# Early-phase constants gathered in one tile that the FFN row preparation uses again, and the weight-block sums of FFN block 1 made ahead through DRAM

A Trainium2 kernel in Tile, reviewed for correctness before it was run.

## The reference

~~~python
import jax, jax.numpy as jnp
from jax import lax
import numpy as np
D_MODEL = 1024
BATCH = 1
SEQ = 1024
DEPTH = 1
MEM_LEN = 256
HEAD_DIM = 64
NSA_HEADS = 8
NSA_GROUPS = 2
NSA_HPG = NSA_HEADS // NSA_GROUPS
NSA_WIDTH = NSA_HEADS * HEAD_DIM
KV_WIDTH = NSA_GROUPS * HEAD_DIM
CMP_BLOCK = 32
CMP_STRIDE = 16
CMP_HIDDEN = 256
SLC_BLOCK = 64
SLC_TOPK = 16
WINDOW = 512
NSA_Q_BLOCK = 64
FORCE = 1e6
CONV_WIDTH = 512
CONV_KSIZE = 31
MEM_HEADS = 4
MEM_HEAD_DIM = 128
MEM_WIDTH = MEM_HEADS * MEM_HEAD_DIM
N_BRANCH = 3
D_FF = -(-8 * D_MODEL // (3 * 256)) * 256
IN_COLS = NSA_WIDTH + 6 * KV_WIDTH + 3 * NSA_HEADS + 2 * CONV_WIDTH + MEM_WIDTH + N_BRANCH * D_MODEL
RMS_EPS = 1e-6
LN_EPS = 1e-5
kernel_name = "nsa_conformer_memxattn_gated_hybrid"
def rms_norm(x, g):
    xf = x.astype(jnp.float32)
    y = xf * lax.rsqrt(jnp.mean(xf * xf, axis=-1, keepdims=True) + RMS_EPS)
    return (y * g.astype(jnp.float32)).astype(x.dtype)
def layer_norm(x, g, b):
    xf = x.astype(jnp.float32)
    mu = jnp.mean(xf, axis=-1, keepdims=True)
    var = jnp.mean(jnp.square(xf - mu), axis=-1, keepdims=True)
    y = (xf - mu) * lax.rsqrt(var + LN_EPS) * g.astype(jnp.float32) + b.astype(jnp.float32)
    return y.astype(x.dtype)
def masked_softmax(s, mask):
    s = jnp.where(mask, s.astype(jnp.float32), -jnp.inf)
    m = jnp.max(s, axis=-1, keepdims=True)
    m = jnp.where(jnp.isfinite(m), m, 0.0)
    e = jnp.exp(s - m)
    den = jnp.sum(e, axis=-1, keepdims=True)
    return e / jnp.where(den > 0, den, 1.0)
def compress_blocks(kv, pos, w1, w2):
    b, g, s, dh = kv.shape
    chunks = kv.reshape(b, g, s // CMP_STRIDE, CMP_STRIDE, dh)
    blocks = jnp.concatenate([chunks[:, :, :-1], chunks[:, :, 1:]], axis=3)
    blocks = (blocks + pos).reshape(b, g, blocks.shape[2], CMP_BLOCK * dh)
    return jax.nn.gelu(blocks @ w1) @ w2
def nsa_attention(q, kc, vc, ks, vs, kw, vw, gate):
    b, g, hpg, s, dh = q.shape
    n_c = kc.shape[2]
    n_sel = ks.shape[2]
    topk = min(SLC_TOPK, n_sel)
    ratio = SLC_BLOCK // CMP_STRIDE
    scale = dh ** -0.5
    qb_len = NSA_Q_BLOCK
    cmp_end = jnp.arange(n_c) * CMP_STRIDE + CMP_BLOCK - 1
    sel_ids = jnp.arange(n_sel)
    bi = jnp.arange(b)[:, None, None, None]
    gi = jnp.arange(g)[None, :, None, None]
    def block(qb):
        q0 = qb * qb_len
        t = q0 + jnp.arange(qb_len)
        qq = lax.dynamic_slice_in_dim(q, q0, qb_len, axis=3) * scale
        gg = lax.dynamic_slice_in_dim(gate, q0, qb_len, axis=3)
        s_c = jnp.einsum('bghqd,bgcd->bghqc', qq, kc)
        p_c = masked_softmax(s_c, cmp_end[None, :] <= t[:, None])
        o_c = jnp.einsum('bghqc,bgcd->bghqd', p_c.astype(vc.dtype), vc)
        imp = jnp.sum(p_c, axis=2)
        imp = jnp.pad(imp, ((0, 0), (0, 0), (0, 0), (1, ratio * (n_sel + 1) - n_c - 1)))
        rows = imp.reshape(b, g, qb_len, n_sel + 1, ratio)
        imp_s = jnp.sum(rows[..., :-1, :], axis=-1) + rows[..., 1:, 0]
        cur = t // SLC_BLOCK
        forced = (sel_ids[None, :] == 0) | (sel_ids[None, :] == cur[:, None]) | (sel_ids[None, :] == cur[:, None] - 1)
        future = sel_ids[None, :] * SLC_BLOCK > t[:, None]
        imp_s = jnp.where(forced, FORCE, jnp.where(future, -FORCE, imp_s))
        _, idx = lax.top_k(imp_s, topk)
        k_g = ks[bi, gi, idx]
        v_g = vs[bi, gi, idx]
        tok = idx[..., None] * SLC_BLOCK + jnp.arange(SLC_BLOCK)
        s_s = jnp.einsum('bghqd,bgqkld->bghqkl', qq, k_g).reshape(b, g, hpg, qb_len, topk * SLC_BLOCK)
        m_s = (tok <= t[:, None, None]).reshape(b, g, 1, qb_len, topk * SLC_BLOCK)
        p_s = masked_softmax(s_s, m_s).reshape(b, g, hpg, qb_len, topk, SLC_BLOCK)
        o_s = jnp.einsum('bghqkl,bgqkld->bghqd', p_s.astype(v_g.dtype), v_g)
        kwb = lax.dynamic_slice_in_dim(kw, q0, WINDOW + qb_len, axis=2)
        vwb = lax.dynamic_slice_in_dim(vw, q0, WINDOW + qb_len, axis=2)
        pos = q0 - WINDOW + jnp.arange(WINDOW + qb_len)
        diff = t[:, None] - pos[None, :]
        m_w = (diff >= 0) & (diff < WINDOW) & (pos[None, :] >= 0)
        s_w = jnp.einsum('bghqd,bgkd->bghqk', qq, kwb)
        p_w = masked_softmax(s_w, m_w)
        o_w = jnp.einsum('bghqk,bgkd->bghqd', p_w.astype(vwb.dtype), vwb)
        return gg[..., 0:1] * o_c + gg[..., 1:2] * o_s + gg[..., 2:3] * o_w
    out = lax.map(block, jnp.arange(s // qb_len))
    out = jnp.transpose(out, (1, 0, 4, 2, 3, 5))
    return out.reshape(b, s, g * hpg * dh)
def hybrid_layer(x, mem, norm_mix, w_in, nsa_qk_norm, cmp_pos, cmp_w1, cmp_w2, w_nsa_out,
                 conv_w, conv_b, conv_ln_g, conv_ln_b, w_conv_out, norm_mem, w_mem_kv,
                 mem_qk_norm, w_mem_out, w_out, norm_ffn, w_gate, w_up, w_down):
    b, s, _ = x.shape
    xn = rms_norm(x, norm_mix)
    proj = xn @ w_in
    sizes = [NSA_WIDTH, 6 * KV_WIDTH, 3 * NSA_HEADS, 2 * CONV_WIDTH, MEM_WIDTH, N_BRANCH * D_MODEL]
    points = [int(p) for p in np.cumsum(sizes)[:-1]]
    q_nsa, kv_nsa, g_nsa, conv_in, q_mem, g_merge = jnp.split(proj, points, axis=-1)
    def heads(t_, n):
        return jnp.transpose(t_.reshape(b, s, n, HEAD_DIM), (0, 2, 1, 3))
    q = rms_norm(heads(q_nsa, NSA_HEADS), nsa_qk_norm[0]).reshape(b, NSA_GROUPS, NSA_HPG, s, HEAD_DIM)
    k_c, v_c, k_s, v_s, k_w, v_w = [heads(t_, NSA_GROUPS) for t_ in jnp.split(kv_nsa, 6, axis=-1)]
    kc = rms_norm(compress_blocks(k_c, cmp_pos[0], cmp_w1[0], cmp_w2[0]), nsa_qk_norm[1])
    vc = compress_blocks(v_c, cmp_pos[1], cmp_w1[1], cmp_w2[1])
    n_sel = s // SLC_BLOCK
    ks = rms_norm(k_s, nsa_qk_norm[2]).reshape(b, NSA_GROUPS, n_sel, SLC_BLOCK, HEAD_DIM)
    vs = v_s.reshape(b, NSA_GROUPS, n_sel, SLC_BLOCK, HEAD_DIM)
    pad = ((0, 0), (0, 0), (WINDOW, 0), (0, 0))
    kw = jnp.pad(rms_norm(k_w, nsa_qk_norm[3]), pad)
    vw = jnp.pad(v_w, pad)
    gate = jnp.transpose(jax.nn.sigmoid(g_nsa).reshape(b, s, NSA_GROUPS, NSA_HPG, 3), (0, 2, 3, 1, 4))
    o_nsa = nsa_attention(q, kc, vc, ks, vs, kw, vw, gate)
    br_nsa = o_nsa @ w_nsa_out
    a, ag = jnp.split(conv_in, 2, axis=-1)
    u = a * jax.nn.sigmoid(ag)
    u = jnp.pad(u, ((0, 0), (CONV_KSIZE - 1, 0), (0, 0)))
    u = lax.conv_general_dilated(u, conv_w, (1,), 'VALID', dimension_numbers=('NWC', 'WIO', 'NWC'),
                                 feature_group_count=CONV_WIDTH) + conv_b
    u = jax.nn.silu(layer_norm(u, conv_ln_g, conv_ln_b))
    br_conv = u @ w_conv_out
    qm = rms_norm(q_mem.reshape(b, s, MEM_HEADS, MEM_HEAD_DIM), mem_qk_norm[0])
    kvm = rms_norm(mem, norm_mem) @ w_mem_kv
    km, vm = jnp.split(kvm, 2, axis=-1)
    km = rms_norm(km.reshape(b, -1, MEM_HEADS, MEM_HEAD_DIM), mem_qk_norm[1])
    vm = vm.reshape(b, -1, MEM_HEADS, MEM_HEAD_DIM)
    s_m = jnp.einsum('bshd,bmhd->bhsm', qm, km).astype(jnp.float32) * (MEM_HEAD_DIM ** -0.5)
    p_m = jax.nn.softmax(s_m, axis=-1)
    o_m = jnp.einsum('bhsm,bmhd->bshd', p_m.astype(vm.dtype), vm).reshape(b, s, MEM_WIDTH)
    br_mem = o_m @ w_mem_out
    gm = jax.nn.sigmoid(g_merge).reshape(b, s, N_BRANCH, D_MODEL)
    merged = gm[:, :, 0] * br_nsa + gm[:, :, 1] * br_conv + gm[:, :, 2] * br_mem
    h = x + merged @ w_out
    hn = rms_norm(h, norm_ffn)
    return h + (jax.nn.silu(hn @ w_gate) * (hn @ w_up)) @ w_down
def setup_inputs(seed: int = 0) -> dict:
    key = jax.random.key(seed)
    k = jax.random.split(key, 24)
    f32 = jnp.float32
    L = DEPTH
    def nrm(kk, shape, fan_in):
        return jax.random.normal(kk, shape, f32) * (fan_in ** -0.5)
    def gain(kk, shape):
        return 1.0 + 0.02 * jax.random.normal(kk, shape, f32)
    def small(kk, shape):
        return 0.01 * jax.random.normal(kk, shape, f32)
    return {
        "x": jax.random.normal(k[0], (BATCH, SEQ, D_MODEL), f32),
        "mem": jax.random.normal(k[1], (BATCH, MEM_LEN, D_MODEL), f32),
        "norm_mix": gain(k[2], (L, D_MODEL)),
        "w_in": nrm(k[3], (L, D_MODEL, IN_COLS), D_MODEL),
        "nsa_qk_norm": gain(k[4], (L, 4, HEAD_DIM)),
        "cmp_pos": 2.0 * small(k[5], (L, 2, CMP_BLOCK, HEAD_DIM)),
        "cmp_w1": nrm(k[6], (L, 2, CMP_BLOCK * HEAD_DIM, CMP_HIDDEN), CMP_BLOCK * HEAD_DIM),
        "cmp_w2": nrm(k[7], (L, 2, CMP_HIDDEN, HEAD_DIM), CMP_HIDDEN),
        "w_nsa_out": nrm(k[8], (L, NSA_WIDTH, D_MODEL), NSA_WIDTH),
        "conv_w": nrm(k[9], (L, CONV_KSIZE, 1, CONV_WIDTH), CONV_KSIZE),
        "conv_b": small(k[10], (L, CONV_WIDTH)),
        "conv_ln_g": gain(k[11], (L, CONV_WIDTH)),
        "conv_ln_b": small(k[12], (L, CONV_WIDTH)),
        "w_conv_out": nrm(k[13], (L, CONV_WIDTH, D_MODEL), CONV_WIDTH),
        "norm_mem": gain(k[14], (L, D_MODEL)),
        "w_mem_kv": nrm(k[15], (L, D_MODEL, 2 * MEM_WIDTH), D_MODEL),
        "mem_qk_norm": gain(k[16], (L, 2, MEM_HEAD_DIM)),
        "w_mem_out": nrm(k[17], (L, MEM_WIDTH, D_MODEL), MEM_WIDTH),
        "w_out": nrm(k[18], (L, D_MODEL, D_MODEL), D_MODEL),
        "norm_ffn": gain(k[19], (L, D_MODEL)),
        "w_gate": nrm(k[20], (L, D_MODEL, D_FF), D_MODEL),
        "w_up": nrm(k[21], (L, D_MODEL, D_FF), D_MODEL),
        "w_down": nrm(k[22], (L, D_FF, D_MODEL), D_FF),
    }
def reference(x, mem, norm_mix, w_in, nsa_qk_norm, cmp_pos, cmp_w1, cmp_w2, w_nsa_out,
              conv_w, conv_b, conv_ln_g, conv_ln_b, w_conv_out, norm_mem, w_mem_kv,
              mem_qk_norm, w_mem_out, w_out, norm_ffn, w_gate, w_up, w_down):
    h = x
    for l in range(DEPTH):
        h = hybrid_layer(h, mem, norm_mix[l], w_in[l], nsa_qk_norm[l], cmp_pos[l], cmp_w1[l], cmp_w2[l],
                         w_nsa_out[l], conv_w[l], conv_b[l], conv_ln_g[l], conv_ln_b[l], w_conv_out[l],
                         norm_mem[l], w_mem_kv[l], mem_qk_norm[l], w_mem_out[l], w_out[l], norm_ffn[l],
                         w_gate[l], w_up[l], w_down[l])
    return h
_drawn_inputs = setup_inputs
def setup_inputs(seed=0):
    import zlib
    import numpy as np
    out = dict(_drawn_inputs(seed))
    spreads = {}
    factors = {'norm_mix': 6.408,
     'nsa_qk_norm': 8.0,
     'cmp_pos': 31.723,
     'conv_b': 39.999,
     'conv_ln_g': 32.906,
     'conv_ln_b': 182.206,
     'norm_mem': 8.0,
     'mem_qk_norm': 8.0,
     'norm_ffn': 14.336}
    for name, (base, spread) in spreads.items():
        noise = np.random.default_rng([zlib.crc32(name.encode()), seed]).standard_normal(out[name].shape)
        drawn = base * np.exp(spread * noise) if base else spread * noise
        out[name] = __import__('jax').numpy.asarray(drawn.astype(out[name].dtype))
    for name, factor in factors.items():
        out[name] = (out[name] * factor).astype(out[name].dtype)
    return out
~~~

## The kernel before

This version passed the check below.

Parts that the change does not touch are left out, as marked.

~~~python
from contextlib import ExitStack
import concourse.bass as bass
import concourse.tile as tile
from concourse import mybir
from concourse.masks import make_identity
from concourse._compat import with_exitstack
F32 = mybir.dt.float32
F32R = mybir.dt.float32r
BF16 = mybir.dt.bfloat16
AF = mybir.ActivationFunctionType
OP = mybir.AluOpType
AX = mybir.AxisListType
PSUM = bass.MemoryType.PSUM
DRAM = bass.MemoryType.DRAM
P = 128
S = 1024
D = 1024
NT = S // P
KT = D // P
FF = 2816
MEM = 256
NEG = -1.0e30
BIG = 3.0e38
RMS_EPS = 1e-6
LN_EPS = 1e-5
C_Q, C_KC, C_VC, C_KV, C_G, C_A, C_AG, C_QM, C_GM = 0, 512, 640, 768, 1280, 1304, 1816, 2328, 2840
TAPS = 31
FILL, TAP = 2000000, 1000000
ORDER = mybir.DependencyInfo(mybir.DependencyClass.NoSync, mybir.DependencyReason.DATA)
N_EARLY = 12
WB, SPREAD = 6, 84
TAP_LEAD = 12
N_MAIN, N_W, N_F = 16, 3, 2
@with_exitstack
def hybrid_layer_kernel(
    ctx: ExitStack, tc, x, mem, norm_mix, w_in, nsa_qk_norm, cmp_pos, cmp_w1, cmp_w2, w_nsa_out,
    conv_w, conv_b, conv_ln_g, conv_ln_b, w_conv_out, norm_mem, w_mem_kv, mem_qk_norm, w_mem_out,
    w_out, norm_ffn, w_gate, w_up, w_down, out,
):
    nc = tc.nc
    x, mem, out = x[0], mem[0], out[0]
    w_in, w_mem_kv, w_out = w_in[0], w_mem_kv[0], w_out[0]
    w_gate, w_up, w_down = w_gate[0], w_up[0], w_down[0]
    cp = ctx.enter_context(tc.tile_pool(name="consts", bufs=1))
    slabs = ctx.enter_context(tc.tile_pool(name="slabs", bufs=N_MAIN))
    wsp = ctx.enter_context(tc.tile_pool(name="wsp", bufs=N_W))
    wfp = ctx.enter_context(tc.tile_pool(name="wfp", bufs=N_F))
    stage = ctx.enter_context(tc.tile_pool(name="stage", bufs=2))
    t4p = ctx.enter_context(tc.tile_pool(name="t4p", bufs=4))
    t2p = ctx.enter_context(tc.tile_pool(name="t2p", bufs=6))
    fstp = ctx.enter_context(tc.tile_pool(name="fstp", bufs=1))
    fzp = ctx.enter_context(tc.tile_pool(name="fzp", bufs=2))
    smp = ctx.enter_context(tc.tile_pool(name="smp", bufs=12))
    cnt = [3, 2, 2]
    psp = [ctx.enter_context(tc.tile_pool(name=f"psp{i}", bufs=c, space=PSUM)) for i, c in enumerate(cnt)]
    pfp = ctx.enter_context(tc.tile_pool(name="pfp", bufs=8 - sum(cnt), space=PSUM))
    drp = ctx.enter_context(tc.tile_pool(name="drp", bufs=1, space=DRAM))
# ... lines 58 to 61 left out
    def slab(shape, dt=F32R):
        return slabs.tile([P] + shape, dt, tag="slab", name=nm("slab"))
    def wslab(shape, dt=F32R):
        return wsp.tile([P] + shape, dt, tag="wsl", name=nm("wsl"))
    def fslab(shape, dt=F32R):
        return wfp.tile([P] + shape, dt, tag="fsl", name=nm("fsl"))
# ... lines 68 to 71 left out
    def t4(shape, dt=F32):
        return t4p.tile([P] + shape, dt, tag="t4", name=nm("t4"))
    def t2(shape, dt=F32, p=P):
        return t2p.tile([p] + shape, dt, tag="t2", name=nm("t2"))
    def small(n):
        if n > 8:
            return smp.tile([P, n], F32, tag="smw", name=nm("smw"), bufs=3)
        return smp.tile([P, n], F32, tag="sm", name=nm("sm"))
    order = [i for j in range(max(cnt)) for i, c in enumerate(cnt) if j < c]
    def bank(shape, dt=F32, p=P, at=None):
        if at is None:
            turn[1] += 1
            at = order[turn[1] % len(order)]
        return psp[at].tile([p] + shape, dt, tag=f"ps{at}", name=nm("ps"))
    def fbank(shape, dt=F32, p=P):
        return pfp.tile([p] + shape, dt, tag="pf", name=nm("pf"))
# ... lines 88 to 91 left out
    def const(shape, dt, name, p=P):
        return cp.tile([p] + shape, dt, tag=name, name=name)
    class low:
# ... lines 95 to 99 left out
        def __exit__(self, *a):
            tc.cur_priority = self.was
    def sub(eng, o, a, b):
        eng.tensor_tensor(o, a, b, op=OP.subtract)
    def split(hi, lo, src, eng=None):
# ... lines 105 to 123 left out
        mm(o, ah, bl, False, False)
        mm(o, al, bh, False, stop)
        return first
    warm = small(1)
    nc.vector.memset(warm, 1.0)
    nc.scalar.activation(warm, warm, AF.Sqrt)
    eye = t2([P])
    make_identity(nc, eye)
    identr = const([P], F32R, "identr")
    nc.vector.tensor_copy(identr, eye)
    ident = identr.bitcast(F32)
    ones = const([P], F32, "ones")
    nc.vector.memset(ones, 1.0 / 512)
    strip = const([768], BF16, "strip")
    nc.gpsimd.memset(strip, 0.0)
    nc.gpsimd.affine_select(strip[:, :P], strip[:, :P], pattern=[[1, P]], base=0, channel_multiplier=-1,
                            compare_op=OP.is_gt, fill=NEG)
    nc.gpsimd.affine_select(strip[:, 640:], strip[:, 640:], pattern=[[-1, P]], base=0, channel_multiplier=1,
                            compare_op=OP.is_ge, fill=NEG)
    cmask = const([NT, 64], BF16, "cmask")
    nc.gpsimd.memset(cmask, 0.0)
    nc.gpsimd.affine_select(cmask, cmask, pattern=[[P, NT], [-16, 64]], base=-31, channel_multiplier=1,
                            compare_op=OP.is_ge, fill=NEG)
    rowok = const([1], F32, "rowok")
    nc.gpsimd.memset(rowok, 1.0)
    nc.gpsimd.affine_select(rowok, rowok, pattern=[[0, 1]], base=-31, channel_multiplier=1,
                            compare_op=OP.is_ge, fill=0.0)
    gn = const([4, 64], F32, "gn")
    gm = const([2, P], F32, "gm")
    cw = const([4, TAPS + 3], F32, "cw")
    pos = const([2, 16], F32, "pos")
    w2s = const([2, 2, 64], F32, "w2s")
    gsb = const([NT, 24], F32, "gsb")
    rqm = const([NT, 4], F32, "rqm")
    rqn = const([NT, 8], F32, "rqn")
    klast = const([2, P], F32R, "klast")
    vcmp = const([2, P], F32R, "vcmp")
    pd = drp.tile([2, 4, 2, 4, 32, 4, P], F32, tag="pd", name="pd")
    zd = drp.tile([3, KT, P, S], F32, tag="zd", name="zd")
    ud = drp.tile([4, P, S], F32, tag="ud", name="ud")
    od = drp.tile([4, P, S], F32, tag="od", name="od")
    md = drp.tile([4, P, 2, S], F32, tag="md", name="md")
    qraw = drp.tile([2, NT, P, 512], F32, tag="qraw", name="qraw")
    qt_m = drp.tile([NT, 4, 32, 4, P], F32, tag="qt_m", name="qt_m")
    qt_n = drp.tile([NT, 2, 2, 32, 4, P], F32, tag="qt_n", name="qt_n")
    gcol = const([2 * KT], F32, "gcol")
    def follow(m, i, why):
        tc.add_manual_dep(m.ins, i.name, ORDER, reason=why)
    his = []
    def norm_row(v, after=None):
        ss = small(1)
        m = nc.scalar.activation(t2([D], BF16), v, AF.Square, accum_out=ss)
        if after is not None:
            follow(m, after, "squares between casts")
        r = recip_rms(ss, D, RMS_EPS, 1)
        nc.vector.tensor_scalar(v, v, r, None, op0=OP.mult)
    def turn_pair(src, g0, dests, after=None):
        for kp in range(4):
            b = turned_pair([src[:, tt, :] for tt in range(2)], kp, after)
            hi, lo = dests(kp)
            for kk in range(2):
                g = gcol[:, g0 + 2 * kp + kk:g0 + 2 * kp + kk + 1]
# ... lines 186 to 197 left out
    XN = [[None] * 4 for _ in range(2)]
# ... lines 199 to 215 left out
    def unit(src, shape, alloc=wslab, eng=None, load=False, after=None):
        if alloc is fslab:
            st = fstp.tile([P] + shape, F32, tag="fst", name=nm("fst"))
        else:
            st = stage.tile([P] + shape, F32, tag="st", name=nm("st"))
# ... lines 221 to 249 left out
    def wide_unit(w, c0, u, alloc=wslab):
        st = stage.tile([P, 2, 512], F32, tag="st", name=nm("st"))
        nc.sync.dma_start(st, wide_rows(w, c0, u))
        if alloc is t4:
            w_ = (t4([2, 512], F32R), t4([2, 512], F32R))
        else:
            w_ = alloc([2, 2, 512])
# ... lines 257 to 275 left out
    def queries(ws, t, j, stat):
        h = stat.shape[2]
        ps = wide_proj(ws, t)
        raw, sq = t2([512]), t2([h, 512 // h])
        m = nc.scalar.copy(raw, ps)
        if j == 0:
            follow(m, roots[-1], "behind the next rows' roots")
        nc.sync.dma_start(qraw[j, t], raw)
        nc.scalar.activation(sq, ps.rearrange("p (h d) -> p h d", h=h), AF.Square)
        nc.vector.tensor_reduce(stat[:, t, :], sq, axis=AX.X, op=OP.add)
    def stat_rms(stat):
        nc.scalar.activation(stat, stat, AF.Sqrt, scale=stat.shape[2] / 512.0, bias=RMS_EPS)
        nc.vector.reciprocal(stat, stat)
    def square_queries(j, t, stat, after=None):
        h = stat.shape[2]
        raw, sq = t2([512]), t2([512])
        nc.sync.dma_start(raw, qraw[j, t])
        v = raw.rearrange("p (h d) -> p h d", h=h)
        m = nc.gpsimd.tensor_tensor(v, v, stat[:, t, :, None].to_broadcast([P, h, 512 // h]), op=OP.mult)
        if after is not None:
            follow(m, after, "scaled behind the memory values' parts")
        if j == 0:
            nc.vector.transpose(sq.rearrange("p (c h s) -> p h c s", c=4, h=4),
                                raw.rearrange("p (h c s) -> p h c s", h=4, c=4))
            o = qt_m[t].rearrange("c r a x -> r c a x")
        else:
            for g in range(2):
                nc.vector.transpose(sq.rearrange("p (g c h s) -> p g h c s", g=2, c=2, h=4)[:, g],
                                    raw.rearrange("p (g h c s) -> p g h c s", g=2, h=4, c=2)[:, g])
            o = qt_n[t].rearrange("g c r a x -> r (g c) a x")
        for a in range(4):
            nc.sync.dma_start(o[:, :, a], sq[32 * a:32 * a + 32].rearrange("p (c x) -> p c x", c=4))
    def heads_norm(v, qn):
# ... lines 309 to 311 left out
        ss = small(a * h)
        nc.vector.tensor_reduce(ss, sq.rearrange("p a h d -> p (a h) d"), axis=AX.X, op=OP.add)
        r = recip_rms(ss, d, RMS_EPS, a * h)
        rb = r.rearrange("p (a h) -> p a h", a=a)[:, :, :, None].to_broadcast([P, a, h, d])
# ... lines 316 to 328 left out
    ws = [wide_unit(w_in, C_QM, u, alloc=slab) for u in range(2)]
    raw_w = [t4([2, 512]) for _ in range(2)]
    for u in range(2):
        nc.sync.dma_start(raw_w[u], wide_rows(w_in, C_QM, 2 + u))
    xin += [rows2(x, tp * 256) for tp in range(1, 4)]
    nc.sync.dma_start(gm, mem_qk_norm.to_broadcast([P, 2, P]))
    nc.gpsimd.tensor_tensor(gm[:, 1, :], gm[:, 1, :], gm[:, 0, :], op=OP.mult)
    rows_x(0)
    turn_x(0)
# ... lines 338 to 343 left out
    rows_x(1)
    for t in range(NT):
        queries(ws, t, 0, rqm)
        if t % 2 == 0 and t < NT - 2:
            turn_x(t // 2 + 1)
            if t // 2 + 2 < 4:
                rows_x(t // 2 + 2)
    stat_rms(rqm)
    nc.sync.dma_start(gn, nsa_qk_norm.to_broadcast([P, 4, 64]))
    nc.vector.tensor_tensor(gn[:, 1:4, :], gn[:, 1:4, :], gn[:, 0, None, :].to_broadcast([P, 3, 64]), op=OP.mult)
    rows = t2([512], p=TAPS + 3)
    nc.sync.dma_start(rows[0:TAPS, :], conv_w[0, :, 0, :])
# ... lines 356 to 367 left out
    nc.vector.tensor_copy(pos, b)
    nc.sync.dma_start(w2s, cmp_w2[0].rearrange("s (j p) d -> p s j d", p=P))
    tw = drp.tile([4, 2, P, 2, 512], F32, tag="tw", name="tw")
    def out_rows(kh, dh, u):
        return wide_rows(w_out, dh * 512, 2 * kh + u)
    def weight_sums():
        for u in range(2):
            b11, b12, b22, b21 = (t4([2, 512]) for _ in range(4))
            for b_, kh, dh in ((b11, 0, 0), (b12, 0, 1), (b22, 1, 1), (b21, 1, 0)):
                follow(nc.sync.dma_start(b_, out_rows(kh, dh, u)), products[-1][0], "behind the queries' products")
            sub(nc.vector, b11, b12, b11)
            sub(nc.vector, b12, b22, b12)
            sub(nc.vector, b22, b22, b11)
            sub(nc.vector, b21, b21, b22)
            for i, b_ in enumerate((b11, b22, b12, b21)):
                nc.sync.dma_start(tw[i, u], b_)
    U, taps, first_tap = [], [], None
    def tap(ct, s):
        u, acc = U[ct][:, 0], U[ct][:, 1]
        if s == 0:
            return nc.vector.tensor_scalar(acc, u, cw[:, ct, 30:31], cw[:, ct, 31:32], op0=OP.mult, op1=OP.add)
        return nc.vector.scalar_tensor_tensor(acc[:, s:], u[:, :S - s], cw[:, ct, 30 - s:31 - s], acc[:, s:],
                                              op0=OP.mult, op1=OP.add)
    for ct in range(4):
        wag = col_unit(w_in, C_AG + ct * P)
# ... lines 393 to 407 left out
    st = stage.tile([P, KT, 24], F32, tag="st", name=nm("st"))
# ... lines 409 to 411 left out
    split(wg[:, :, 0:24], wg[:, :, 32:56], st)
    gT = t4([S])
    for half in range(2):
        c = slice(half * 512, (half + 1) * 512)
# ... lines 416 to 419 left out
        nc.scalar.copy(gT[:24, c], ps[32:56])
        nc.vector.tensor_tensor(gT[:24, c], ps[:24], gT[:24, c], op=OP.add)
        nc.scalar.activation(gT[:24, c], gT[:24, c], AF.Sigmoid)
    b = bank([NT, 24])
    for t in range(NT):
        nc.tensor.transpose(b[:, t, :], gT[:24, t * P:(t + 1) * P], ident[:24, :24])
    nc.vector.tensor_copy(gsb, b)
    def compress_in(kind, c0):
        w = col_unit(w_in, c0)
        raw = t4([2, 512])
        for half in range(2):
            ps = chan_proj(w, half)
            for g in range(2):
                for par in range(2):
                    o = raw[par * 64:(par + 1) * 64, g, half * 256:(half + 1) * 256]
                    i = ps[g * 64:(g + 1) * 64, par::2]
                    nc.scalar.copy(o, i)
        rv = raw.rearrange("p g (i m) -> p m g i", m=8)
        AB = slab([2, 8, 2, 64], F32)
        A, B = AB[:, 0], AB[:, 1]
        nc.vector.tensor_tensor(A, rv, pos[:, kind, 0:8, None, None].to_broadcast([P, 8, 2, 64]), op=OP.add)
        nc.gpsimd.memset(B[:, :, :, 63:64], 0.0)
        for g in range(2):
            nc.vector.tensor_tensor(B[:, :, g, 0:63], rv[:, :, g, 1:64],
                                    pos[:, kind, 8:16, None].to_broadcast([P, 8, 63]), op=OP.add)
        return A, B
    def compress(kind, A, B):
# ... lines 447 to 458 left out
    def compress_out(kind, hT, after=None):
        o = bank([64])
        for j in range(2):
            m = mm(o, hT[:, j, :], w2s[:, kind, j, :], j == 0, j == 1)
            if after is not None:
                follow(m, after, "second layer behind products")
# ... lines 465 to 490 left out
    MN = [slab([2, 4, 256]) for _ in range(2)]
# ... lines 492 to 494 left out
    KM = slab([2, 4, 256])
    VM = slab([2, 2, 512])
# ... lines 497 to 519 left out
    def mem_queries(raw):
        QM = t4([2, 2, 2, 4, 32], F32R)
# ... lines 522 to 550 left out
    def mem_squares(hp, tp, pm):
        T_ = t4([2, 4, 2, 2, 32])
# ... lines 553 to 558 left out
    def mem_load(hp, tp):
        PT = slab([2, 2, 4, 2, 2, 32])
# ... lines 561 to 585 left out
    def mem_attention(ws):
        raws, PT = [mem_qload(0), mem_qload(1)], {}
        QM = mem_queries(raws.pop(0))
        for u in range(8):
# ... lines 590 to 592 left out
            if u < 7:
                QM = mem_queries(raws.pop(0))
# ... lines 595 to 608 left out
    KSW = [slab([2, S]) for _ in range(2)]
# ... lines 610 to 614 left out
    VSW = [slab([NT, 2, P]) for _ in range(2)]
# ... lines 616 to 641 left out
    with low(TAP):
        along = products[first_tap:]
        total, run, j = sum(n for _, n in along), 0, 0
        for m, n in along:
            while j < len(taps) and run * (len(taps) + TAP_LEAD) >= j * total:
                tc.add_manual_dep(tap(*taps[j]).ins, m.name, ORDER, reason="taps along the projections")
# ... lines 648 to 659 left out
    wd = drp.tile([2 * NT, 20, 32, 4, P], F32, tag="wd", name="wd")
# ... lines 661 to 681 left out
    def turn_q(i, g):
        QT = stage.tile([P, 2, 4, 4, 32], F32R, tag="st", name=nm("qt"))
        split(QT[:, 0], QT[:, 1], QN[(i, g)].rearrange("p a h s -> p h a s"), nc.gpsimd)
        QS[(i, g)] = QT.rearrange("p l h a s -> p l h (a s)")
    def scores(i, g, br, hp):
# ... lines 687 to 689 left out
        QT = QS[(i, g)]
# ... lines 691 to 777 left out
    def window_parts(i, g, j0):
# ... lines 779 to 781 left out
        if j0 == 0 and nb > 4:
            WF[(i, g)] = t4([2, 4, 4, 32], F32R)
            square_load(WF[(i, g)][:, 0:1], i, g, 4)
        n = min(2, nb - j0)
        if j0 == 4:
            lo, hi = WF[(i, g)][:, 0:1], WF[(i, g)][:, 1:2]
        else:
            lo, hi = WT[(i, g)][:, j0:j0 + n], t4([2, 4, 4, 32], F32R)[:, :n]
        m, _ = split(hi, lo, lo.bitcast(F32), nc.gpsimd)
        follow(m, exps[-1], "parts behind the last exponential")
        wcasts.append(m.ins)
        WP[(i, g, j0)] = (hi, lo)
    def window_products(i, g, j0):
# ... lines 795 to 798 left out
        for j in range(min(2, nb - j0)):
            for hl, t_ in enumerate(WP[(i, g, j0)]):
                m = mm(o, VSW[1][:, k0 + j0 + j, g, :], t_[:, j].rearrange("p a h q -> p h a q"),
                       False, j0 + j == nb - 1 and hl == 1)
        if j0 < 4:
            anchors.append((WB + nb, m.ins))
    def heads_out(i, g):
        o = OB[(i, g)]
        bot = t2([4, P], p=64)
        nc.scalar.copy(bot, o[64:128])
        nc.vector.tensor_tensor(bot, o[0:64], bot, op=OP.add)
        put = lambda: follow(
            nc.sync.dma_start(od[2 * g:2 * g + 2, :, i * P:(i + 1) * P].rearrange("c (h d) t -> d (c h) t", d=64), bot),
            exps[-1], "stored behind the last exponential")
        due.setdefault(4 * (2 * i + g) + 10, []).insert(0, put)
    def values(u, tiles):
# ... lines 815 to 829 left out
        for j0 in range(0, nb, 2):
            js = range(j0, min(j0 + 2, nb))
            b = bank([2, 2, P], at=1)
            pt = t4([2, 2, 2 * P], F32R)
            for j in js:
                for h in range(2):
# ... lines 836 to 845 left out
    due = {}
    for n in range(2 * NT):
        i, g = n // 2, n % 2
        for at, br, hp in ((0, 2, 0), (1, 2, 1), (2, 1, 0), (3, 1, 1)):
            step = 4 * n + at
            for f_ in due.pop(step, []):
                f_()
            if (br, hp) == (2, 1) and n + 1 < 2 * NT:
                load_q((n + 1) // 2, (n + 1) % 2)
            if (br, hp) == (1, 0) and n + 1 < 2 * NT:
                turn_q((n + 1) // 2, (n + 1) % 2)
            if step in (4 * (2 * NT - 1), 4 * (2 * NT - 1) + 2):
                for k in range(len(mem_in), len(mem_in) + 2):
                    mem_in.append(slab([2, S]))
# ... lines 860 to 883 left out
    with low(FILL):
# ... lines 885 to 887 left out
        for n_, h_ in halves:
            b_, d_ = (2, 0, 1)[n_ // KT], n_ % KT
            if h_ == 0:
                ws[n_] = col_unit(w_in, C_GM + b_ * D + d_ * P, alloc=fslab,
                                  eng=nc.vector if n_ < N_EARLY else nc.gpsimd)
            w = ws[n_]
            ps = fbank([512])
            for k in range(KT):
                first = mm3(ps, w[:, 0, k, :], w[:, 1, k, :], xn(0, k, h_), xn(1, k, h_), k == 0, k == KT - 1)
                if n_ >= N_EARLY:
                    tc.add_manual_dep(first.ins, spread[j].name, ORDER, reason="spread over the attention")
                    j += 1
            z = fzp.tile([P, 512], F32, tag="fz", name=nm("fz"))
# ... lines 901 to 903 left out
    def layer_norm(units):
        U = [slab([2, S], F32) for _ in range(4)]
        for ct in range(4):
            follow(nc.sync.dma_start(U[ct][:, 1], ud[ct]), squares[-1], "behind the last squares")
        def sum4(part):
            for a, b_ in ((0, 1), (2, 3), (0, 2)):
                i0 = U[a][:, part] if (a, b_) != (0, 2) else U[0][:, 0]
                i1 = U[b_][:, part] if (a, b_) != (0, 2) else U[2][:, 0]
                nc.vector.tensor_tensor(U[a][:, 0], i0, i1, op=OP.add)
                yield
        halves = [slice(half * 512, (half + 1) * 512) for half in range(2)]
# ... lines 915 to 946 left out
    def heads_in(k):
        w = slab([2, S])
        raw = w[:, 1].bitcast(F32)
        nc.sync.dma_start(raw, od[k])
        split(w[:, 0], w[:, 1], raw)
        return w
    def alt(dp, th):
        return acc[dp].rearrange("p d (q h c) -> p d h q c", q=2, h=2)[:, :, th]
    acc = [slab([2, S], F32) for _ in range(4)]
    MG = [[None] * 4 for _ in range(2)]
    branches = ((2, w_mem_out), (0, w_nsa_out), (1, w_conv_out))
    nxt, conv = mem_in, []
    steps = layer_norm(conv)
    for n_, (br, wt) in enumerate(branches):
        ins = nxt
        for dp in range(4):
# ... lines 963 to 969 left out
            for d_ in (2 * dp, 2 * dp + 1):
                for _ in range(2 if n_ else (1, 1, 1, 1, 2, 2, 3, 3)[d_]):
                    next(steps, None)
                wc = (d_ % 2) * P
                zz = t4([S])
                nc.sync.dma_start(zz, zd[br, d_])
                follow(nc.scalar.activation(zz, zz, AF.Sigmoid), exps[-1], "behind the last exponential")
                for half in range(2):
# ... lines 978 to 988 left out
                    else:
                        nc.vector.tensor_tensor(z, ps, z, op=OP.mult)
                        nc.gpsimd.tensor_tensor(a, a, z, op=OP.add)
                for th in range(0 if n_ < 2 else 2 if dp > 1 else 1):
                    if d_ % 2 == 0:
# ... lines 994 to 997 left out
    hd = drp.tile([4, P, 2, D], F32, tag="hd", name="hd")
    FH = FF // P // 2
    ad = drp.tile([FF // P, P, S], F32, tag="ad", name="ad")
    ads = drp.tile([4, FH, P, 512], F32, tag="ads", name="ads")
    def emit_act(f, half, a):
        nc.sync.dma_start(ad[f][:, half * 512:(half + 1) * 512], a)
    def left_low(f, a0, a1):
        s_ = t2([512])
        sub(nc.gpsimd, s_, a0, a1)
        nc.sync.dma_start(ads[2, f], s_)
    def left_high(f, a0, a1):
# ... lines 1009 to 1011 left out
        nc.sync.dma_start(s_[:, 1], ad[k][:, :512])
        nc.gpsimd.tensor_tensor(s_[:, 0], a1, s_[:, 0], op=OP.add)
        sub(nc.gpsimd, s_[:, 1], s_[:, 0], s_[:, 1])
        sub(nc.gpsimd, s_[:, 2], a0, s_[:, 1])
        nc.sync.dma_start(ads[0, k], s_[:, 0])
        nc.sync.dma_start(ads[1, k], s_[:, 1])
        nc.sync.dma_start(ads[3, k], s_[:, 2])
    def gate_up(f):
        return [col_unit(w, f * P, alloc=anyslab) for w in (w_gate, w_up)]
    T = [[None] * 2 for _ in range(4)]
    raw, held, last = [None, None], [[], []], []
    def sb_fz():
        return fzp.tile([P, 2, 256], F32, tag="fz", name=nm("fz"))
    js = [[None] * 2 for _ in range(4)]
    def scale_h(t):
        ss = small(1)
        nc.vector.tensor_tensor(ss, sq2[t][:, 0:1], sq2[t][:, 1:2], op=OP.add)
        r = recip_rms(ss, D, RMS_EPS, 1)
        js[t // 2][t % 2] = t4([D])
        nc.vector.scalar_tensor_tensor(js[t // 2][t % 2], H[t // 2][:, t % 2, :], r, gff, op0=OP.mult, op1=OP.mult)
    def norm_h(tp, at=(None, None)):
        half, q = tp % 2, tp // 2
        c = slice(q * 256, (q + 1) * 256)
        if q == 0:
            for kp in range(4):
                XN[half][kp] = slab([2, 2, 512])
        rows_at = []
        def turned(kp):
            b = turned_pair(js[tp], kp, at=at[kp % 2])
            rows_at.append(split(XN[half][kp][:, 0, :, c], XN[half][kp][:, 1, :, c], b))
            return b
        def keep(n, j, v, c=c):
            if T[n][j] is None:
                T[n][j] = slab([2, 2, 512])
            two = split(T[n][j][:, 0, :, c], T[n][j][:, 1, :, c], v)
            if last:
                for pair_ in last:
                    for m, behind in zip(two, pair_):
                        tc.add_manual_dep(m.ins, behind.ins.name, ORDER, reason="sums' parts behind the rows'")
        if half == 0:
            raw[0], raw[1] = [sb_fz() for _ in range(2)], t4([2, 2, 256])
            for kp in range(4):
                nc.scalar.copy(raw[0][kp] if kp < 2 else raw[1][:, kp - 2], turned(kp))
            return
        if q == 1:
            rows = [turned(kp) for kp in range(4)]
            last.extend(rows_at)
            for f_ in held[0]:
                f_()
            held[0].clear()
        for j in range(2):
            r0, r1 = (rows[j], rows[j + 2]) if q == 1 else (turned(j), turned(j + 2))
            l0, l1 = raw[0][j], raw[1][:, j]
            d0, d1, d2 = (t2([2, 256]) for _ in range(3))
            sub(nc.vector, d0, r0, l0)
            sub(nc.vector, d1, r1, d0)
            eng = nc.vector if q == 1 else nc.gpsimd
            sub(eng, d2, d1, l0)
            sub(eng, l1, l1, d1)
            keep(0, j, d0)
            later = [lambda n=n, j=j, v=v: keep(n, j, v) for n, v in ((1, d1), (2, d2))]
            held[0] += later
            held[1].append(lambda j=j, v=l1: keep(3, j, v))
            if q == 1:
                for f_ in held[0] + held[1][j::2]:
                    f_()
                held[0].clear()
    gff = fstp.tile([P, D], F32, tag="fst", name="gff")
    nc.sync.dma_start(gff, norm_ffn.to_broadcast([P, D]))
    sq2 = [small(2) for _ in range(NT)]
    H = [slab([2, D], F32) for _ in range(4)]
    for tp in range(4):
        nc.sync.dma_start(H[tp], x[tp * 256:(tp + 1) * 256, :].rearrange("(a p) c -> p a c", p=P))
    units = [0]
    def out_operand(srcs, eng=None):
        ws = []
        for src in srcs:
            al = (lambda s_: fslab(s_)) if units[0] % 5 in (1, 3) else wslab
            units[0] += 1
            ws.append(unit(src, [2, 512], alloc=al, eng=eng))
        return ws
    def plain_out(kh, dh, eng=None):
        return out_operand([out_rows(kh, dh, u) for u in range(2)], eng)
    def sum_out(i, eng=None):
        return out_operand([tw[i, u] for u in range(2)], eng)
    def acc_sum(o, a_, b_, op):
        for i in range(2):
            oo, aa, bb = (alt(v[0] + i, v[1]) for v in (o, a_, b_))
            nc.vector.tensor_tensor(oo, aa, bb, op=op)
    def sum_parts(kh, th):
        ws = []
        for dp in (2 * kh, 2 * kh + 1):
            w = slab([2, 2, 512])
            wv = w.rearrange("p l k (q c) -> p l k q c", q=2)
            split(wv[:, 0], wv[:, 1], alt(dp, th))
            ws.append(w)
        return lambda hl, k, j: ws[k // 2][:, hl, k % 2, j * P:(j + 1) * P]
    def plain_part(kh, th):
        return lambda hl, k, j: MG[th][2 * kh + k // 2][:, hl, k % 2, j * P:(j + 1) * P]
    X = [bank([512], at=0) for _ in range(3)] + [fbank([512])]
    Y = [bank([512], at=1 + j // 2) for j in range(4)]
    def out_tile(B, j, a_, ws, start, stop):
        for k in range(4):
            w = ws[k // 2]
            for n_, (ha, hb) in enumerate(((0, 0), (0, 1), (1, 0))):
                nc.tensor.matmul(B[j], a_(ha, k, j), w[:, hb, k % 2, :], start=start and k == 0 and n_ == 0,
                                 stop=stop and k == 3 and n_ == 2, skip_group_check=True)
    def out_into(B, j, th, dh, final):
        tp, tt = 2 * (j // 2) + th, j % 2
        h = H[tp][:, tt, dh * 512:(dh + 1) * 512]
        nc.vector.tensor_tensor(h, B[j], h, op=OP.add)
        if final:
            t = 2 * tp + tt
            nc.scalar.activation(strip[:, :512], h, AF.Square, accum_out=sq2[t][:, dh:dh + 1])
    def out_product(B, a_, ws, start, intos, js_=range(4)):
        for j in js_:
            out_tile(B, j, a_, ws, start, True)
            for th, dh, final in intos:
                out_into(B, j, th, dh, final)
    out_product(X, plain_part(0, 0), plain_out(0, 0), True, [(0, 0, False)])
    out_product(Y, plain_part(1, 0), plain_out(1, 0), True, [(0, 0, True)])
    acc_sum((2, 1), (0, 1), (2, 1), OP.add)
    acc_sum((0, 1), (0, 0), (0, 1), OP.subtract)
    acc_sum((0, 0), (2, 1), (0, 0), OP.subtract)
    acc_sum((2, 0), (2, 0), (0, 0), OP.subtract)
    out_product(X, sum_parts(0, 0), sum_out(1), False, [(0, 1, False)])
    out_product(Y, sum_parts(1, 1), sum_out(0), True, [(1, 1, False)])
    out_product(X, sum_parts(0, 1), sum_out(2, nc.gpsimd), False, [(1, 1, True)])
    s4, ws3, ws4 = sum_parts(1, 0), plain_out(1, 1, nc.gpsimd), sum_out(3, nc.gpsimd)
    w0 = [col_unit(w_gate, 0)]
    turn[0] += 4
    def row_done(j, th):
# ... lines 1144 to 1147 left out
    for q in range(2):
# ... lines 1149 to 1153 left out
        if q:
            w0.append(col_unit(w_up, 0))
        for j in (2 * q, 2 * q + 1):
            out_product(X, plain_part(1, 1), ws4, False, [(1, 0, True)], [j])
# ... lines 1158 to 1161 left out
    def first_part(n_, half, q):
        a, b = q * 256, (q + 1) * 256
        w, o = w0[n_], first[half][n_]
        for k in range(KT):
            mm3(o[:, a:b], w[:, 0, k, :], w[:, 1, k, :], xn(0, k, half, a, b), xn(1, k, half, a, b), k == 0,
                k == KT - 1)
    def first_act(half):
        s_ = t2([512])
        nc.scalar.activation(s_, first[half][0], AF.Silu)
        nc.vector.tensor_tensor(s_, first[half][1], s_, op=OP.mult)
        emit_act(0, half, s_)
        return s_
    for n_ in range(2):
        for half in range(2):
            first_part(n_, half, 0)
    norm_h(2, (1, 2))
    for n_ in range(2):
        first_part(n_, 0, 1)
    a0 = first_act(0)
    norm_h(3, (1, 2))
    for n_ in range(2):
        first_part(n_, 1, 1)
    left_low(0, a0, first_act(1))
    def pieces(f):
        st = []
        for w in (w_gate, w_up):
            r = stage.tile([P, 2, 4, P], F32, tag="st", name=nm("st"))
            nc.sync.dma_start(r, w[:, f * P:(f + 1) * P].rearrange("(u k p) c -> p u k c", p=P, u=2))
            st.append(r)
        g, u = st
        s12, s34 = t4([2, 4, P]), t4([2, 4, P])
        gp = nc.gpsimd
        gp.tensor_tensor(s12[:, 0], u[:, 0], u[:, 1], op=OP.add)
        sub(gp, s12[:, 1], s12[:, 0], g[:, 0])
        sub(gp, s34[:, 0], g[:, 0], u[:, 0])
        sub(gp, s34[:, 1], g[:, 1], s12[:, 1])
        if f % 2 == 0:
            A, S12, S34 = (wslab([2, 2, 4, P]) for _ in range(3))
            U = fstp.tile([P, 2, 4, P], F32R, tag="fst", name=nm("u2"))
            U = (U[:, 0], U[:, 1])
        else:
            A, S12, S34 = (al([2, 2, 4, P]) for al in (fslab, fslab, slab))
            U = tuple(fzp.tile([P, 4, P], F32R, tag="fz", name=nm("u2")) for _ in range(2))
        split(A[:, 0], A[:, 1], g)
        split(S12[:, 0], S12[:, 1], s12)
        split(U[0], U[1], u[:, 1])
        split(S34[:, 0], S34[:, 1], s34)
        return A, S12, S34, U
    def product(w, o):
        ps = anybank([512])
        for k in range(4):
            mm3(ps, w(0, k), w(1, k), o(0, k), o(1, k), k == 0, k == 3)
        return ps
    def seven(f, A, S12, S34, U):
        def wt(t, n_):
            return lambda hl, k: t[:, hl, n_, k, :]
        def xb(half, u):
            return lambda hl, k: xn(hl, 4 * u + k, half)
        def ts(n_):
            return lambda hl, k: T[n_][k // 2][:, hl, k % 2, :]
        def plus(o, a_, b_):
            nc.vector.tensor_tensor(o, a_, b_, op=OP.add)
        p1, c11, u4, c22, c21 = (t2([512]) for _ in range(5))
        nc.scalar.copy(p1, product(wt(A, 0), xb(0, 0)))
        plus(c11, product(wt(A, 1), xb(0, 1)), p1)
        nc.scalar.activation(c11, c11, AF.Silu)
        plus(p1, product(wt(S12, 1), ts(1)), p1)
        p5 = product(wt(S12, 0), ts(0))
        plus(u4, p5, p1)
        plus(u4, product(wt(S34, 1), xb(1, 1)), u4)
        nc.scalar.activation(u4, u4, AF.Silu)
        plus(p1, product(wt(S34, 0), ts(2)), p1)
        plus(c22, p5, p1)
        nc.gpsimd.tensor_tensor(u4, u4, c22, op=OP.mult)
        emit_act(f, 1, u4)
        plus(c21, product(lambda hl, k: U[hl][:, k, :], ts(3)), p1)
        nc.gpsimd.tensor_tensor(c11, c11, c21, op=OP.mult)
        emit_act(f, 0, c11)
        (left_low if f < FH else left_high)(f, c11, u4)
# ... lines 1241 to 1248 left out
    X, Y = [[fbank([512]) if i is None else bank([512], at=i) for i in at] for at in pools]
    H = [slab([2, D], F32) for _ in range(4)]
    def ch(k):
        return chain[k // 2][:, k % 2]
    def src2():
        turn[0] += 1
        if turn[0] % 3:
            return t4([2, 512])
        return stage.tile([P, 2, 512], F32, tag="st", name=nm("st"))
    def wq(k, kh, dh):
# ... lines 1259 to 1275 left out
    def p5(k):
        c = pair(ch(k), ads[0, k], wq(k, 0, 1))
        sub(nc.vector, c[:, 1], c[:, 1], one(wq(k, 0, 0)))
        return c
    def p6(k):
        c = ch(k)
        nc.sync.dma_start(c[:, 0], ads[1, k])
        sub(nc.vector, c[:, 1], one(wq(k, 1, 1)), c[:, 1])
        return c
    def p3(k):
        return pair(src2(), ads[3, k], wq(k, 1, 1))
    def p7(k):
        c = pair(src2(), ads[2, k], wq(k, 1, 1))
        sub(nc.vector, c[:, 1], c[:, 1], one(wq(k, 0, 1)))
        return c
    def p2(k):
        return pair(src2(), aq(k, 0, 1), wq(k, 1, 0))
    def p4(k):
        c = pair(src2(), aq(k, 1, 1), wq(k, 1, 0))
        sub(nc.vector, c[:, 1], c[:, 1], ch(k)[:, 1])
        return c
    def product(B, srcs, start, last=False):
# ... lines 1298 to 1302 left out
        def run(k, t, o):
            r = slice(t * P, (t + 1) * P)
            ah, al, bh, bl = o[:, 0, 0, r], o[:, 1, 0, r], o[:, 0, 1], o[:, 1, 1]
            for j, (a_, b_) in enumerate(((ah, bh), (ah, bl), (al, bh))):
                nc.tensor.matmul(B[t], a_, b_, start=start and k == 0 and j == 0, stop=k == FH - 1 and j == 2,
                                 skip_group_check=True)
# ... lines 1309 to 1318 left out
    def into(B, th, dh, final):
        for t in range(4):
            tp = 2 * (t // 2) + th
            h = H[tp][:, t % 2, cols[dh]]
            nc.vector.tensor_tensor(h, B[t], h, op=OP.add)
            if final:
                r0 = tp * 256 + t % 2 * P
# ... lines 1326 to 1340 left out
_INS = ["x", "mem", "norm_mix", "w_in", "nsa_qk_norm", "cmp_pos", "cmp_w1", "cmp_w2", "w_nsa_out", "conv_w", "conv_b",
        "conv_ln_g", "conv_ln_b", "w_conv_out", "norm_mem", "w_mem_kv", "mem_qk_norm", "w_mem_out", "w_out",
        "norm_ffn", "w_gate", "w_up", "w_down"]
_OUTS = [((1, 1024, 1024), "float32")]
def kernel(**inputs):
# ... lines 1346 to 1352 left out
    for name in _INS:
        a = _np.ascontiguousarray(inputs[name])
        arrays[f"in_{name}_dram"] = a
        args.append(nc.dram_tensor(f"in_{name}_dram", a.shape, _mybir.dt.from_np(a.dtype), kind="ExternalInput").ap())
    for i, (shape, dtype) in enumerate(_OUTS):
        dt = _mybir.dt.from_np(_np.dtype(dtype))
        args.append(nc.dram_tensor(f"out_{i}_dram", shape, dt, kind="ExternalOutput").ap())
# ... lines 1360 to 1364 left out
~~~

## The change

The change takes pressure off the `t4` pool around the start of the feed-forward phase. Five constants that are dead by then (`gn`, `gm`, `w2s`, `gsb`, `rqn`) become views of one 4 KiB-per-partition tile, `spent`, and `norm_h` keeps its left-half rows there instead of in a fresh `t4` tile. The gpsimd block sums for weight block 1 are computed before the output projection and parked in the DRAM tile `es`. `pieces(1)` then loads them straight into the low halves of its operand slabs and splits them in place.

~~~diff
--- before.py
+++ after.py
@@ -147,16 +147,17 @@
     rowok = const([1], F32, "rowok")
     nc.gpsimd.memset(rowok, 1.0)
     nc.gpsimd.affine_select(rowok, rowok, pattern=[[0, 1]], base=-31, channel_multiplier=1,
                             compare_op=OP.is_ge, fill=0.0)
-    gn = const([4, 64], F32, "gn")
-    gm = const([2, P], F32, "gm")
+    spent = const([1024], F32, "spent")
+    gn = spent[:, 0:256].rearrange("p (a d) -> p a d", a=4)
+    gm = spent[:, 256:512].rearrange("p (a d) -> p a d", a=2)
     cw = const([4, TAPS + 3], F32, "cw")
     pos = const([2, 16], F32, "pos")
-    w2s = const([2, 2, 64], F32, "w2s")
-    gsb = const([NT, 24], F32, "gsb")
+    w2s = spent[:, 512:768].rearrange("p (s j d) -> p s j d", s=2, j=2)
+    gsb = spent[:, 768:960].rearrange("p (t c) -> p t c", t=NT)
     rqm = const([NT, 4], F32, "rqm")
-    rqn = const([NT, 8], F32, "rqn")
+    rqn = spent[:, 960:1024].rearrange("p (t h) -> p t h", t=NT)
     klast = const([2, P], F32R, "klast")
     vcmp = const([2, P], F32R, "vcmp")
     pd = drp.tile([2, 4, 2, 4, 32, 4, P], F32, tag="pd", name="pd")
     zd = drp.tile([3, KT, P, S], F32, tag="zd", name="zd")
@@ -1048,9 +1049,10 @@
                 for pair_ in last:
                     for m, behind in zip(two, pair_):
                         tc.add_manual_dep(m.ins, behind.ins.name, ORDER, reason="sums' parts behind the rows'")
         if half == 0:
-            raw[0], raw[1] = [sb_fz() for _ in range(2)], t4([2, 2, 256])
+            raw[0] = [sb_fz() for _ in range(2)]
+            raw[1] = spent.rearrange("p (j k c) -> p j k c", j=2, k=2)
             for kp in range(4):
                 nc.scalar.copy(raw[0][kp] if kp < 2 else raw[1][:, kp - 2], turned(kp))
             return
         if q == 1:
@@ -1107,8 +1109,25 @@
             ws.append(w)
         return lambda hl, k, j: ws[k // 2][:, hl, k % 2, j * P:(j + 1) * P]
     def plain_part(kh, th):
         return lambda hl, k, j: MG[th][2 * kh + k // 2][:, hl, k % 2, j * P:(j + 1) * P]
+    es = drp.tile([2, P, 2, 4, P], F32, tag="es", name="es")
+    def halves_of(w, f):
+        return w[:, f * P:(f + 1) * P].rearrange("(u k p) c -> p u k c", p=P, u=2)
+    def early_sums(f):
+        g, u, s12 = (t4([2, 4, P]) for _ in range(3))
+        for r, w in ((g, w_gate), (u, w_up)):
+            nc.sync.dma_start(r, halves_of(w, f))
+        block_sums(s12, u, g, u)
+        nc.sync.dma_start(es[0], s12)
+        nc.sync.dma_start(es[1], u)
+    def block_sums(s12, s34, g, u):
+        gp = nc.gpsimd
+        gp.tensor_tensor(s12[:, 0], u[:, 0], u[:, 1], op=OP.add)
+        sub(gp, s12[:, 1], s12[:, 0], g[:, 0])
+        sub(gp, s34[:, 0], g[:, 0], u[:, 0])
+        sub(gp, s34[:, 1], g[:, 1], s12[:, 1])
+    early_sums(1)
     X = [bank([512], at=0) for _ in range(3)] + [fbank([512])]
     Y = [bank([512], at=1 + j // 2) for j in range(4)]
     def out_tile(B, j, a_, ws, start, stop):
         for k in range(4):
@@ -1185,24 +1204,25 @@
     def pieces(f):
         st = []
         for w in (w_gate, w_up):
             r = stage.tile([P, 2, 4, P], F32, tag="st", name=nm("st"))
-            nc.sync.dma_start(r, w[:, f * P:(f + 1) * P].rearrange("(u k p) c -> p u k c", p=P, u=2))
+            nc.sync.dma_start(r, halves_of(w, f))
             st.append(r)
         g, u = st
-        s12, s34 = t4([2, 4, P]), t4([2, 4, P])
-        gp = nc.gpsimd
-        gp.tensor_tensor(s12[:, 0], u[:, 0], u[:, 1], op=OP.add)
-        sub(gp, s12[:, 1], s12[:, 0], g[:, 0])
-        sub(gp, s34[:, 0], g[:, 0], u[:, 0])
-        sub(gp, s34[:, 1], g[:, 1], s12[:, 1])
         if f % 2 == 0:
             A, S12, S34 = (wslab([2, 2, 4, P]) for _ in range(3))
             U = fstp.tile([P, 2, 4, P], F32R, tag="fst", name=nm("u2"))
             U = (U[:, 0], U[:, 1])
         else:
             A, S12, S34 = (al([2, 2, 4, P]) for al in (fslab, fslab, slab))
             U = tuple(fzp.tile([P, 4, P], F32R, tag="fz", name=nm("u2")) for _ in range(2))
+        if f == 1:
+            s12, s34 = (w[:, 1].bitcast(F32) for w in (S12, S34))
+            for i, raw_ in enumerate((s12, s34)):
+                nc.sync.dma_start(raw_, es[i])
+        else:
+            s12, s34 = t4([2, 4, P]), t4([2, 4, P])
+            block_sums(s12, s34, g, u)
         split(A[:, 0], A[:, 1], g)
         split(S12[:, 0], S12[:, 1], s12)
         split(U[0], U[1], u[:, 1])
         split(S34[:, 0], S34[:, 1], s34)
~~~

## The check

The check is the build for the chip, then a run in the instruction-level simulator with its race detector on. The run must end, and the outputs must be finite and agree with the reference within bounds. The ways it can end:

A. it passes
B. a data race: two accesses to the same memory (SBUF, PSUM or DRAM) that nothing orders, a PSUM bank conflict among them
C. a semaphore race: a wait that different increments can meet, or an increment or clear that is not ordered with a wait and can change what the wait sees
D. deadlock or hang: instructions wait on each other for ever, whether the build finds the cycle, the simulator stops, or the run times out
E. NaN or inf turns up in an output or on the way
F. wrong values: finite, but they differ from the reference by more than the check allows
G. a read of memory that was never written or still holds another tile's data, or an access out of bounds
H. the build refuses the kernel: no space, an operand or instruction that the hardware rules do not allow, or a check of the builder such as low-precision accumulation
I. the chip stops the program with an error

## The review, before the run

**Layout of `spent`.** The views cover 0:256, 256:512, 512:768, 768:960 and 960:1024. The sizes are 4·64, 2·128, 2·2·64, 8·24 and 8·8, so they are disjoint and fill 1024 floats. The five old constants took 4096 bytes per partition, so SBUF use does not grow. All are contiguous splits, so DMA, reduce and broadcast uses keep their shapes.

**Old contents against new.** Keys' gains, memory gains, the compression layer, gates and query statistics are all read before the first `norm_h` in code order. Tile orders the `nc.scalar.copy` into `spent` behind those readers. Every manual edge shown points to an earlier instruction, so no cycle appears.

**`early_sums(1)`.** `block_sums(s12, u, g, u)` runs in place on `u`. `s12[:, 0]` reads both halves of `u` first. Next `u[:, 0]` becomes g0−u0, and `u[:, 1]` becomes g1−`s12[:, 1]`. No overwritten half is read later, so the sums equal the old ones. It takes three of the four `t4` slots and waits only on loads and gpsimd work.

**`es`.** It is a Tile DRAM tile, as `tw` is, so the reload is ordered behind the store. `es[i]` is [P,2,4,P], which matches `S12[:, 1]`. Both sides of the DMA are F32, so there is no cast; the Trainium skill's "DMA: Bandwidth & Descriptors" page ties casts to the GpSimd queue.

**In-place split.** `split(S12[:, 0], S12[:, 1], s12)`, with the source in the low half, is the form `heads_in` already uses.

**Slots in `pieces(1)`.** `S12` is now first written before `A`. Both need the two `fsl` slots, and earlier holders finish without needing `pieces(1)`. No deadlock follows.

**`raw[1]` across `norm_h` calls: least trust.** The old code made a new `t4` tile whenever `half == 0`, that is for tp 0 and again for tp 2. Now both calls name the same bytes. The question is whether the first contents are dead by tp 2.

- tp 0 (half 0, q 0) copies kp 2 and 3 into `spent`.
- tp 1 (half 1, q 0) does `sub(eng, l1, l1, d1)` in `spent`, then only defers: `held[1].append(lambda j=j, v=l1: keep(3, j, v))`. The flush is under `if q == 1:`, so it does not run. `held[1]` is [q0 j0, q0 j1], both pointing into `spent`.
- tp 2 (half 0, q 1) runs `nc.scalar.copy(... raw[1][:, kp - 2], turned(kp))`, overwriting all of `spent`.
- tp 3 (half 1, q 1) subtracts in place again, then runs `held[1][j::2]`. For j = 0 that is q0 j0 and q1 j0; for j = 1 it is q0 j1 and q1 j1. Both lambdas of each pair read the same bytes.

So columns 0:256 of `T[3][j]` receive the values meant for 256:512. Tile orders the accesses as written, so this is no race, and the bytes are written, finite and owned by a live tile.

`held[1]` is kept apart from `held[0]`, which is flushed at the start of tp 3. The stride `[j::2]` fits two q 0 entries still waiting there. Only a flush of `held[1]` in the omitted lines between tp 1 and tp 2 would save it, and nothing shown suggests one.

**Size of the error.** `T[3]` feeds `plus(c21, product(lambda hl, k: U[hl][:, k, :], ts(3)), p1)`, and `c21` is the up projection of half 0. Its columns 0:256 are tokens 0 to 255, wrong for every block that goes through `seven`.

`norm_ffn` is near 14.3, so an entry of the four-term sum `T[3]` has a spread near 28. The difference of two unrelated ones is near 40. Over 512 rows of weights with spread 1/32 the error is about 0.707·40 ≈ 28, against a true up projection near 14. The affected quarter of the output cannot agree.

Chances: A 5%, B 1%, C 0.5%, D 3%, E 0.5%, F 87%, G 1%, H 1.5%, I 0.5%.

Forecast: F

## The result

The version gave wrong values.

~~~text
output 0 (1, 1024, 1024): relative error 8.836e-01 (under 2e-2 is asked for); farthest at (0, 196, 787): -919.3849487304688 for 302.4354553222656
~~~

## The repair

A later version passed the same check. Against the failing version:

~~~diff
--- before.py
+++ after.py
@@ -983,19 +983,19 @@
                         mm3(ps, w[:, 0, k, wc:wc + P], w[:, 1, k, wc:wc + P],
                             i_[:, 0, half * 512:(half + 1) * 512], i_[:, 1, half * 512:(half + 1) * 512],
                             k == 0, k == 3)
                     a = acc[dp][:, d_ % 2, half * 512:(half + 1) * 512]
                     if n_ == 0:
                         nc.scalar.copy(a, ps)
                         nc.vector.tensor_tensor(a, a, z, op=OP.mult)
                     else:
                         nc.vector.tensor_tensor(z, ps, z, op=OP.mult)
-                        nc.gpsimd.tensor_tensor(a, a, z, op=OP.add)
+                        merged = nc.gpsimd.tensor_tensor(a, a, z, op=OP.add)
                 for th in range(0 if n_ < 2 else 2 if dp > 1 else 1):
                     if d_ % 2 == 0:
                         MG[th][dp] = slab([2, 2, 512])
                     m = MG[th][dp].rearrange("p l k (q c) -> p l k q c", q=2)
                     split(m[:, 0, d_ % 2], m[:, 1, d_ % 2], alt(dp, th)[:, d_ % 2])
     turn[0] += 4
     hd = drp.tile([4, P, 2, D], F32, tag="hd", name="hd")
     FH = FF // P // 2
     ad = drp.tile([FF // P, P, S], F32, tag="ad", name="ad")
@@ -1045,19 +1045,19 @@
             if T[n][j] is None:
                 T[n][j] = slab([2, 2, 512])
             two = split(T[n][j][:, 0, :, c], T[n][j][:, 1, :, c], v)
             if last:
                 for pair_ in last:
                     for m, behind in zip(two, pair_):
                         tc.add_manual_dep(m.ins, behind.ins.name, ORDER, reason="sums' parts behind the rows'")
         if half == 0:
             raw[0] = [sb_fz() for _ in range(2)]
-            raw[1] = spent.rearrange("p (j k c) -> p j k c", j=2, k=2)
+            raw[1] = t4([2, 2, 256]) if q else spent.rearrange("p (j k c) -> p j k c", j=2, k=2)
             for kp in range(4):
                 nc.scalar.copy(raw[0][kp] if kp < 2 else raw[1][:, kp - 2], turned(kp))
             return
         if q == 1:
             rows = [turned(kp) for kp in range(4)]
             last.extend(rows_at)
             for f_ in held[0]:
                 f_()
             held[0].clear()
@@ -1110,19 +1110,19 @@
         return lambda hl, k, j: ws[k // 2][:, hl, k % 2, j * P:(j + 1) * P]
     def plain_part(kh, th):
         return lambda hl, k, j: MG[th][2 * kh + k // 2][:, hl, k % 2, j * P:(j + 1) * P]
     es = drp.tile([2, P, 2, 4, P], F32, tag="es", name="es")
     def halves_of(w, f):
         return w[:, f * P:(f + 1) * P].rearrange("(u k p) c -> p u k c", p=P, u=2)
     def early_sums(f):
         g, u, s12 = (t4([2, 4, P]) for _ in range(3))
         for r, w in ((g, w_gate), (u, w_up)):
-            nc.sync.dma_start(r, halves_of(w, f))
+            follow(nc.sync.dma_start(r, halves_of(w, f)), merged.ins, "behind the merge's last sum")
         block_sums(s12, u, g, u)
         nc.sync.dma_start(es[0], s12)
         nc.sync.dma_start(es[1], u)
     def block_sums(s12, s34, g, u):
         gp = nc.gpsimd
         gp.tensor_tensor(s12[:, 0], u[:, 0], u[:, 1], op=OP.add)
         sub(gp, s12[:, 1], s12[:, 0], g[:, 0])
         sub(gp, s34[:, 0], g[:, 0], u[:, 0])
         sub(gp, s34[:, 1], g[:, 1], s12[:, 1])
@@ -1216,20 +1216,21 @@
             A, S12, S34 = (al([2, 2, 4, P]) for al in (fslab, fslab, slab))
             U = tuple(fzp.tile([P, 4, P], F32R, tag="fz", name=nm("u2")) for _ in range(2))
         if f == 1:
             s12, s34 = (w[:, 1].bitcast(F32) for w in (S12, S34))
             for i, raw_ in enumerate((s12, s34)):
                 nc.sync.dma_start(raw_, es[i])
         else:
             s12, s34 = t4([2, 4, P]), t4([2, 4, P])
             block_sums(s12, s34, g, u)
-        split(A[:, 0], A[:, 1], g)
-        split(S12[:, 0], S12[:, 1], s12)
+        early = nc.gpsimd if f == 1 else None
+        split(A[:, 0], A[:, 1], g, early)
+        split(S12[:, 0], S12[:, 1], s12, early)
         split(U[0], U[1], u[:, 1])
         split(S34[:, 0], S34[:, 1], s34)
         return A, S12, S34, U
     def product(w, o):
         ps = anybank([512])
         for k in range(4):
             mm3(ps, w(0, k), w(1, k), o(0, k), o(1, k), k == 0, k == 3)
         return ps
     def seven(f, A, S12, S34, U):
~~~

## Which parts matter

Each of these was run through the same check:

- only the part of the repair at lines 992 to 992 (from `nc.gpsimd.tensor_tensor(a, a, z, op=OP.add)`) of the failing version: gave wrong values, as before
- only the part of the repair at lines 1054 to 1054 (from `raw[1] = spent.rearrange("p (j k c) -> p j k c", j=2, k=2)`) of the failing version: passed the check
- only the part of the repair at lines 1225 to 1226 (from `split(A[:, 0], A[:, 1], g)`) of the failing version: gave wrong values, as before

## Why

**The fault.** The failing line is in `norm_h`, under `if half == 0:`: `raw[1] = spent.rearrange("p (j k c) -> p j k c", j=2, k=2)`. The old line took a new tile there, `t4([2, 2, 256])`, at each of its two executions. With `half, q = tp % 2, tp // 2`, those are tp 0 (q 0) and tp 2 (q 1). After the change both executions name the same bytes, while a value made from the first is still waiting to be used.

**Order of events in code.**

- tp 0 copies kp 2 and 3 into `spent`.
- tp 1 runs `sub(eng, l1, l1, d1)` for j 0 and j 1, so `spent` holds the fourth sum for columns 0:256. It then only stores a closure: `held[1].append(lambda j=j, v=l1: keep(3, j, v))`. The flush is under `if q == 1:`, and q is 0.
- tp 2 runs `nc.scalar.copy(... raw[1][:, kp - 2], turned(kp))` over all 1024 columns of `spent`. The sums of tp 1 are lost.
- tp 3 subtracts in place again and flushes. For j 0, `held[1][j::2]` holds the q 0 and q 1 closures of j 0; for j 1, those of j 1. Each pair has different `c` but views the same bytes.

So columns 0:256 of `T[3][j]` receive the values of columns 256:512. The Python closure kept a view, not the contents. Tile orders accesses as the code issues them, so the late read is properly ordered behind the wrong write. The bytes are written, finite and owned by a live tile, so only the comparison can object.

**Arithmetic to the message.** `ts(3)` is used once, in `plus(c21, product(lambda hl, k: U[hl][:, k, :], ts(3)), p1)`, and `c21` is the up projection of half 0. Columns 0:256 of half 0 come from tp 0, which is tokens 0 to 255. The farthest element, `(0, 196, 787)`, lies in that range. Block 0 of the 22 goes through `first_part` and is untouched; the loop that sends later blocks through `seven` is among the left-out lines. An up projection wrong to this degree in a quarter of the tokens fits a relative error of `8.836e-01`, but the formula of that figure is not shown.

**The repair.** `raw[1] = t4([2, 2, 256]) if q else spent.rearrange("p (j k c) -> p j k c", j=2, k=2)` removes the fault. tp 0 uses `spent`, tp 2 takes its own tile, and the q 0 closures still find their sums at tp 3. Run alone, this line passed the check. It cures the fault: the overwriting is gone.

The parts at line 992 (`merged = ...`) and lines 1225 to 1226 (`split` with `early`) each gave wrong values alone. The edge in `early_sums` on `merged.ins` was not run by itself; the pass without it shows that correctness did not need it. These parts change order and engine choice only. The views in `spent`, the `es` round trip and the in-place splits of `pieces(1)` were all present in the passing run, so they are not at fault.

**Not settled.** The message names one element, so the confinement of the error to tokens 0 to 255 is argued from the code shown, part of the down product being left out, and is not measured. Giving `spent` to tp 2 and a new tile to tp 0 should also work; not run.

## On a chip

The same wrong values would appear on a chip: the code itself overwrites the pending sums and reads them afterwards, in an order that Tile keeps, so timing plays no part. This rests on the code; no run on a chip is shown.

## The review in hindsight

The forecast was right in letter and cause. The deciding step was to follow `raw[1]` over all four `norm_h` calls instead of stopping at the question whether the old constants were dead: "The question is whether the first contents are dead by tp 2." Reading `held[1]` as closures over a view, and seeing that the flush stands under `if q == 1:`, gave the overwritten range exactly.

The review then carried it to a place in the output, tokens 0 to 255, and the farthest element at token 196 agrees. Its estimate of an error about twice the true up projection is compatible with the tool's figure, whose formula is not shown. It also cleared `es`, the in-place sums and the in-place splits, and the run of line 1054 alone bears that out. It left open whether omitted lines might flush `held[1]` early; the result shows that they do not save it. No real flaw stands out.

## What to carry to other kernels

When a tile taken fresh at each call is replaced by one fixed buffer, count every call that writes it, and find the last reader of each call's contents, closures and lists run in a later call included. A stored view keeps the address and not the contents, so a deferred read sees whatever was written last. Automatic ordering follows the accesses as the code issues them; in this run the overwrite showed up only as wrong values.
